# A change to a kernel

A Trainium2 kernel in raw Bass. Each change is traced through the code before it is run; then its result is given, and at the end why.

## The inputs

From the reference program:

~~~python
D_MODEL = 1024
BATCH = 1
SEQ = 512
DEPTH = 2
DEC_BATCH = 8
DEC_SEQ = 4
PAST_LEN = 2048
PAGE_SIZE = 128
N_AB = (DEPTH + 1) // 2
N_C = DEPTH // 2
CONV_W = D_MODEL // 2
CONV_K = 3
N_HEADS = 8
NOPE_DIM = 64
ROPE_DIM = 32
V_DIM = 64
KV_RANK = 256
Q_RANK = 384
ROPE_THETA = 10000.0
ATTN_SCALE = (NOPE_DIM + ROPE_DIM) ** -0.5
Q_BLOCK = 128
MIX_WIDTH_AB = CONV_W + N_HEADS * V_DIM
IN_AB = 3 * CONV_W + Q_RANK + KV_RANK + ROPE_DIM
CHUNK = 128
GMLP_WIDTH = D_MODEL
GMLP_GROUPS = 8
GMLP_GROUP_W = GMLP_WIDTH // GMLP_GROUPS
D_FF = 4 * D_MODEL
PLE_DIM = 256
EPS = 1e-6
kernel_name = 'hybrid_conv_mla_gmlp_decoder_step'
~~~

The reference program's inputs, by name, type and shape:

~~~text
x_prompt: float32 [1, 512, 1024]
x_sample: float32 [8, 4, 1024]
cache_ckv: float32 [1, 160, 128, 256]
cache_kpe: float32 [1, 160, 128, 32]
state_conv: float32 [1, 8, 2, 512]
page_table: int32 [8, 16]
p_prompt: float32 [2, 1, 512, 256]
p_sample: float32 [2, 8, 4, 256]
norm_mix: float32 [2, 1024]
w_in_ab: float32 [1, 1024, 2208]
conv_w: float32 [1, 3, 512]
q_norm: float32 [1, 384]
w_uq: float32 [1, 384, 768]
kv_norm: float32 [1, 256]
w_uk: float32 [1, 256, 8, 64]
w_uv: float32 [1, 256, 8, 64]
w_out_ab: float32 [1, 1024, 1024]
w_in_c: float32 [1, 1024, 2048]
v_norm: float32 [1, 1024]
w_s: float32 [1, 8, 128, 128]
b_s: float32 [1, 8, 128]
w_out_c: float32 [1, 1024, 1024]
norm_ffn: float32 [2, 1024]
w_ff1: float32 [2, 1024, 4096]
w_ff2: float32 [2, 4096, 1024]
norm_ple: float32 [2, 1024]
w_ple_gate: float32 [2, 1024, 1024]
w_ple: float32 [2, 256, 1024]
norm_f: float32 [1024]
~~~

## The kernel

This version passes the check below. Parts that the changes do not touch are left out, as marked.

~~~python
from contextlib import ExitStack
import numpy as np
import concourse.bass as bass
from concourse import mybir
P = 128
D = 1024
KD = D // P
TP, NB, TD = 512, 8, 4
TS = NB * TD
T = TP + TS
TH = T // 2
CW, H, NOPE, ROPE, VD, R, QR = 512, 8, 64, 32, 64, 256, 384
PAGE, NPG, POOL, PAST = 128, 16, 160, 2048
DFF, PLE = 4096, 256
EPS = 1e-6
SCALE = float(NOPE + ROPE) ** -0.5
UNIT = 2048
SLOTS = 4
U_INAB, N_INAB = 0, 9
U_OUTAB = U_INAB + N_INAB
U_FFN = [U_OUTAB + 4, 0]
U_PLE = [U_FFN[0] + 32, 0]
U_INC = U_PLE[0] + 5
U_OUTC = U_INC + 8
U_FFN[1] = U_OUTC + 4
U_PLE[1] = U_FFN[1] + 32
N_UNITS = U_PLE[1] + 5
T_N0 = 2
T_COL = [0, 1, 3, 4, 6, 7]
T_NQ, T_NKV = 5, 8
T_UQ = 9
T_QL = T_UQ + 8
T_UK = T_QL + 1
T_UV = T_UK + 4
T_OUTAB = T_UV + 4
T_N1 = T_OUTAB
T_PP = [T_N1 + 1, 0]
T_N3 = T_PP[0] + 13
T_SP = T_N3 + 1
SPATIAL = {("u", 0, 3): ["n0"], ("u", 0, 4): ["T0"], ("u", 0, 5): ["t0"], ("u", 0, 6): ["t1"],
           ("u", 1, 0): ["t2"], ("u", 1, 1): ["T1"], ("u", 1, 3): ["M0"], ("u", 1, 4): ["m0"], ("u", 1, 5): ["m1"],
           ("u", 1, 6): ["t3"],
           ("u", 2, 0): ["t4"], ("u", 2, 1): ["t5"], ("u", 2, 3): ["m2"], ("u", 2, 4): ["m3"], ("u", 2, 5): ["t6"],
           ("u", 2, 6): ["t7"],
           ("u", 3, 0): ["m4"], ("u", 3, 1): ["m5"], ("u", 3, 3): ["m6"], ("u", 3, 5): ["m7"]}
T_G = {name: T_SP + i for i, name in enumerate(sum(SPATIAL.values(), []))}
T_N4 = T_SP + len(T_G)
T_PP[1] = T_N4 + 1
T_NF = T_PP[1] + 13
PLE_TILES = ["p0", "p1", "norm", "p2", "p3", "p4", "p5", "p6", "p7", "g2", "g3", "g6", "g7"]
T_PLE = [{name: T_PP[l] + i for i, name in enumerate(PLE_TILES)} for l in range(2)]
PLE_AT = {(0, 2): "p1", (0, 3): "norm", (0, 4): "p2", (0, 5): "p3", (0, 6): "p4",
          (1, 0): "p5", (1, 1): "p6", (1, 2): "p7", (1, 3): "g2", (1, 5): "g3"}
H_OUTAB = 0
H_FFN = [8, 0]
H_GATE = [16, 0]
H_OUTC = 24
H_FFN[1] = 32
# ... lines 59 to 68 stand in the diff
    pair, r = divmod(n, 8)
    return 2 * pair + r % 2, r // 2
ORDER = P1, P3, P2, P6, P5, P7, P4 = range(7)
READ = [P2, P6, P3, P7, P5, P4]
BANKS = 6
G_OUTAB = 0
G_FFN = [G_OUTAB + 4, 0]
G_GATE = [G_FFN[0] + 32, 0]
G_INC = G_GATE[0] + 2
G_OUTC = G_INC + 8
G_FFN[1] = G_OUTC + 4
G_GATE[1] = G_FFN[1] + 32
X_OUTAB, X_FFN, X_GATE, X_INC, X_OUTC = 0, (4, 20), (8, 24), 12, 16
TILE_UNITS = [U_PLE[l] + i for l in range(2) for i in (0, 2, 4)]
def unit_of(g):
    return g + U_OUTAB + sum(g >= first for first in (G_GATE[0], G_GATE[0] + 1, G_INC, G_GATE[1], G_GATE[1] + 1))
def group_of(u):
    if u >= U_OUTAB and u not in TILE_UNITS:
        return u - U_OUTAB - sum(u > t for t in TILE_UNITS)
def done(g, product):
    return 7 * g + product + 1
def slot_of(t):
    if t < T_OUTAB:
        return 2 if t == T_N0 else (0, 1, 3)[(t - (t > T_N0)) % 3]
    for l in range(2):
        if t == T_PLE[l]["g6"]:
            return (7 * (G_GATE[l] + 1) + P3) % BANKS // 2
    return 3
def tiles_through(u):
    for l in range(2):
        if U_PLE[l] <= u < U_PLE[l] + 5:
            return T_PLE[l][{0: "p7", 2: "g3", 4: "g7"}[u - U_PLE[l]]] + 1
RING_OF = {3: 1, 4: 0, 5: 1, 6: 0, 7: 1, 8: 0}
def ring_of(u):
    return RING_OF.get(u, u % SLOTS)
def build(nc, a):
    F = mybir.dt.float32
    ACT = mybir.ActivationFunctionType
    ALU = mybir.AluOpType
    AX = mybir.AxisListType.X
    ctx = ExitStack()
    with ctx:
        def sb(name, shape, dt=F):
            return ctx.enter_context(nc.sbuf_tensor(name, shape, dt))
        def sem(name):
            return ctx.enter_context(nc.semaphore(name))
        h = sb("h", [P, KD, T])
        A = sb("A", [P, KD, T])
        B = sb("B", [P, KD, T])
        XIN, HID = (A, B), (B, A)
        ring = sb("ring", [P, SLOTS, UNIT])
        rbuf = sb("rbuf", [P, 2, T])
        sq = sb("sq", [P, 2, T])
        ssum = sb("ssum", [P, T])
        rstd = sb("rstd", [P, T])
        arena = sb("arena", [P, 27432])
        stage = arena[:, 0:9792].rearrange("p (c t) -> p c t", c=18)
        attw = arena[:, 9792:16192]
        S = arena[:, 16192:26432]
        gains = sb("gains", [P, 84])
        ones = sb("ones", [P, P])
        ident = sb("ident", [P, P])
# ... lines 131 to 134 left out
        psum = ctx.enter_context(nc.psum_tensor("psum", [P, 8, 512], F))
# ... lines 136 to 184 left out
        UPS = TP + 2
        ups = lambda c, o, n: up[:, c % 2, UPS:UPS + 48].rearrange("p (b t) -> p b t", b=NB)[:, :, o:o + n]
        tok = lambda x: x.rearrange("p (b t) -> p b t", b=NB)
        rope = B
# ... lines 189 to 204 left out
        work = lambda n: S[:, 4096 + TH * n:4096 + TH * n + TH]
# ... lines 206 to 209 left out
        sum_at = lambda base, n: arena[:, base + TH * n:base + TH * n + TH]
        SUMS = (lambda n, c: sum_at(4 * TH * c, n)), (lambda n, c: sum_at(16 * TH + 4 * TH * c, n))
        XT, HT = (SUMS[0], SUMS[1]), (SUMS[1], SUMS[0])
        XT_AB = lambda n, c: sum_at(10496 + 4 * TH * c if c < 3 else 16 * TH, n)
        XT_IN, XT_OUT = SUMS[1], SUMS[0]
        XT_GATE = SUMS
        bank = lambda g, n: psum[:, (7 * g + n) % BANKS, 0:TH]
        N1, N2 = slice(0, TH), slice(TH, T)
        slot = lambda t: psum[:, 2 * slot_of(t):2 * slot_of(t) + 2, :]
        halves = lambda x: x.rearrange("p (a t) -> p a t", a=2)
        pv = lambda t: slot(t)[:, :, 0:TH]
# ... lines 221 to 248 left out
        half_free = sem("half_free")
# ... lines 250 to 255 left out
        y_full = sem("y_full")
        y_free = sem("y_free")
# ... lines 258 to 303 left out
        stored = sem("stored")
        block = ctx.enter_context(nc.Block())
        @block.sync
        def _(sp):
# ... lines 308 to 315 left out
            for i in range(4):
# ... lines 317 to 320 left out
                elif i == 1:
# ... lines 322 to 352 left out
            sp.dma_start(a["ckvT"].rearrange("(k p) t -> p k t", p=P), ckv).then_inc(stored, 16)
            sp.wait_ge(qs_ready, 1)
            sp.dma_start(a["kpeT"], ssum[64:96, :]).then_inc(stored, 16)
# ... lines 356 to 381 left out
            sp.dma_start(a["convp"].rearrange("p c t -> p (c t)"), ctails[:, 0:8]).then_inc(stored, 16)
            sp.dma_start(a["convs"].rearrange("p c b t -> p (c b t)"), ctails[:, 8:72]).then_inc(stored, 16)
# ... lines 384 to 400 left out
            sp.dma_start(a["vT"].rearrange("(k p) t -> p k t", p=P), vo).then_inc(stored, 16)
            for u in range(U_FFN[1], U_PLE[1]):
                unit(u)
            sp.wait_ge(stored, 80)
# ... lines 405 to 407 left out
            for m in range(KD):
                sp.wait_ge(dve_x, 6 + m)
                sp.dma_start(a["yT"][m * P:(m + 1) * P, :], A[:, m, :]).then_inc(stored, 16)
            sp.wait_ge(stored, 80 + 16 * KD)
        @block.gpsimd
        def _(pool):
# ... lines 414 to 443 left out
            def token_sums(X, XS, c):
                s = [XS(n, c) for n in range(4)]
                step(pool.tensor_tensor(s[0], X[:, 2 * c, N2], X[:, 2 * c, N1], ALU.subtract))
                step(pool.tensor_tensor(s[1], X[:, 2 * c + 1, N2], s[0], ALU.subtract))
                step(pool.tensor_tensor(s[3], X[:, 2 * c + 1, N1], s[1], ALU.subtract))
                step(pool.tensor_tensor(s[2], X[:, 2 * c + 1, N2], X[:, 2 * c, N2], ALU.subtract))
                pool.nop().then_inc(xt_ready, 1)
            def gates(l):
                for c in range(3):
                    pool.wait_ge(x_ready, 8 * (2 + 3 * l) + 2 * c + 2)
                    token_sums(XIN[l], XT_GATE[l], c)
            gates(0)
            for g in range(6):
                if g == 4:
                    pool.wait_ge(dve_x, 5)
                    token_sums(A, XT_OUT, 0)
                    token_sums(A, XT_OUT, 1)
# ... lines 461 to 464 left out
            token_sums(A, XT_OUT, 2)
            gates(1)
        @block.tensor
        def _(pe):
# ... lines 469 to 471 left out
            def ones_tile(t, chunks):
                free(t)
                for n, c in enumerate(chunks):
                    for i in range(2):
                        last = pe.matmul(slot(t)[:, i, 0:TH], ones[:], c[:, TH * i:TH * i + TH],
                                         start=n == 0, stop=n == len(chunks) - 1)
                last.then_inc(psum_full, 1)
            def tile(t, lhs, x, ks, x_sem=None, x_base=0, q=None, q_tiles=0, q_x=0):
# ... lines 480 to 483 left out
                for k in range(ks):
                    if x_sem is not None:
                        pe.wait_ge(x_sem, x_base + k + 1 if q is None or not q_x else q * q_x + (x_base + k + 1))
                    for i in range(2):
                        w = lhs(k)
                        last = pe.matmul(slot(t)[0:w.shape[-1], i, 0:TH], w, x[:, k, TH * i:TH * i + TH],
# ... lines 490 to 516 left out
            def group(g, X, XS, x1, x2, x2_at, xs_at, xs=None, behind=None, border=False):
# ... lines 518 to 520 left out
                for cs in (range(3), range(3, 4)) if border else (range(4),):
# ... lines 522 to 526 left out
                    product(g, P2, quarter(u, 0, 1), lambda c: X[:, 2 * c + 1, N1], x2, lambda c: x2_at(c, 1), cs)
# ... lines 528 to 548 left out
            def ple(l):
# ... lines 550 to 553 left out
                def some(name, j=None):
# ... lines 555 to 557 left out
                    elif name[0] == "p":
                        m = int(name[1])
                        tile(T_PLE[l][name], lambda k: w[:, k, m * P:(m + 1) * P], pemb, 2)
                    else:
# ... lines 562 to 567 left out
                        if name == "g7":
                            free(T_PLE[l][name])
                            for i in range(2):
                                for k in range(KD):
                                    end = pe.matmul(slot(T_PLE[l][name])[:, i, 0:TH], wg[:, k, P:2 * P],
                                                    XIN[l][:, k, TH * i:TH * i + TH], start=k == 0, stop=k == KD - 1)
# ... lines 574 to 588 left out
            def in_ab(n):
                u = n // 2
                w = ring[:, ring_of(u), :].rearrange("p (k m) -> p k m", k=KD)
                def lhs(k):
                    if n == 0 and k == 0:
                        pe.wait_ge(w_first, 16)
                    elif n == 0 and k == 4 or n and n % 2 == 0 and k == 0:
# ... lines 596 to 598 left out
            def conv_half(q):
# ... lines 600 to 603 left out
                if q >= 2:
                    pe.wait_ge(half_free, q - 1)
                for k in range(KD):
                    last = pe.matmul(psum[:, 2 + i, 0:TH], w[:, k, (n % 2) * P:(n % 2 + 1) * P],
                                     A[:, k, TH * i:TH * i + TH], start=k == 0, stop=k == KD - 1)
# ... lines 609 to 629 left out
            for hd in range(H):
                rows = slice(64 * (hd % 2), 64 * (hd % 2) + 64)
                for c in range(3):
                    n = 96 if c < 2 else 64
                    pe.matmul(qlat[0:n, hd % 2, c, hd // 2 * 32:hd // 2 * 32 + 32], wukT[rows, hd // 2, 96 * c:96 * c + n],
                              qs[rows, hd // 2, :], start=True, stop=True)
            for c in range(2):
                last = pe.transpose(qlat[0:32, c, 3, :], ckv[:, c, TP:T], ident[:])
# ... lines 638 to 694 left out
                last.then_inc(ot_full, 1)
            for m in range(4):
                t = T_UK + m
                free(t)
                for k in range(2):
                    last = pe.matmul(slot(t)[:, 0, :], wuk[:, k, m * P:(m + 1) * P], ckv[:, k, 0:TP],
                                     start=k == 0, stop=k == 1)
                last.then_inc(psum_full, 1)
            pe.wait_ge(ql_ready, 1)
            score_pair(0)
            score_pair(1)
            score_new()
            for i in range(4):
                t = T_UV + i
                free(t)
                for k in range(2):
                    last = pe.matmul(slot(t)[:, 0, :], ckv[:, k, i * P:(i + 1) * P], wuv[:, k, :],
                                     start=k == 0, stop=k == 1)
                last.then_inc(psum_full, 1)
            turn(0)
            def paged(n):
                k, step = divmod(n, 4)
                if n == 0:
                    turn_new()
                elif n == 1:
                    values_new()
                elif n == 17:
                    turn_out(0)
                elif n == 33:
                    turn_out(1)
                if step < 2 and k + 1 < N_BLOCKS:
                    score_pair(2 * (k + 1) + step)
                elif step >= 2 and k < N_BLOCKS:
                    values_pair(2 * k + step - 2)
                    if step == 3 and k + 1 < N_BLOCKS:
                        turn(k + 1)
            def out_first(product_n, cs):
                lhs, x, c_sem, x_at = {P1: (quarter(U_OUTAB, 0, 0), lambda c: B[:, 2 * c, N1], None, None),
                                       P3: (wsum(0, 4), lambda c: B[:, 2 * c + 1, N2], None, None),
                                       P2: (quarter(U_OUTAB, 0, 1), lambda c: B[:, 2 * c + 1, N1], None, None),
                                       P6: (wsum(0, 2), lambda c: XT_AB(1, c), xt_ready, lambda c: c + 1)}[product_n]
                product(0, product_n, lhs, x, c_sem, x_at, cs)
            pe.wait_ge(psum_free, T_OUTAB)
            pe.wait_ge(k_rope, H)
            for n in range(NPR + 2):
                if n < NPR:
                    hd, i = item(n)
                    if n >= 2:
                        pe.wait_ge(pexp, n - 1)
                    pe.matmul(psum[:, n % 2, 0:(i + 1) * P], Q[0:96, hd, i * P:(i + 1) * P],
                              K[0:96, hd, 0:(i + 1) * P], start=True, stop=True).then_inc(sc_full, 1)
                if n >= 2:
                    m = n - 2
                    hd, i = item(m)
                    pe.wait_ge(pnorm, m + 1)
                    if m >= 1:
                        pe.wait_ge(pt_ready, m)
                    for j in range(i + 1):
                        last = pe.transpose(psum[:, 7, j * P:(j + 1) * P],
                                            Pp[:, m % 2, j * P:(j + 1) * P], ident[:])
                    last.then_inc(pt_full, 1)
# ... lines 756 to 763 stand in the diff
                elif n == 33:
                    pe.wait_ge(wsum_ready, 1)
                    pe.wait_ge(pexp, 32)
                    out_first(P3, range(2))
                if n >= 2 and m % 2:
                    q = m // 2
                    pe.wait_ge(pt_ready, m + 1)
                    if q >= 1:
                        pe.wait_ge(y_free, q)
                    for j in range(i + 1):
                        for odd in range(2):
                            v_cols = slice((hd - 1 + odd) * VD, (hd + odd) * VD)
# ... lines 776 to 783 stand in the diff
            for hd in range(H):
                for c in range(2):
                    last = pe.matmul(psum[64 * (hd % 2):64 * (hd % 2) + 64, 4, 32 * (hd // 2):32 * (hd // 2) + 32],
                                     wuv[:, c, hd * VD:(hd + 1) * VD], ol[:, c, :, hd, :],
                                     start=c == 0, stop=c == 1)
            last.then_inc(sy_full, 1)
            pe.wait_ge(y_free, NPR // 2)
            out_first(P1, range(2, 4))
            out_first(P2, range(2, 4))
            pe.wait_ge(sy_ready, 1)
            out_first(P3, range(2, 4))
            out_first(P6, range(2, 4))
            product(0, P5, wsum(0, 1), lambda c: XT_AB(0, c), None, None)
            product(0, P7, wsum(0, 3), lambda c: XT_AB(2, c), None, None)
            product(0, P4, quarter(U_OUTAB, 1, 1), lambda c: XT_AB(3, c), None, None)
            for j in range(1, 4):
                group(G_OUTAB + j, B, XT_AB, (None, None), None, lambda c, n: None, lambda c: c + 1)
            ffn(0)
            ple(0)
            def spatial(name):
                kind, g, t = name[0], int(name[1]), T_G[name]
                bk = 6 + (t - T_SP) % 2
                pe.wait_ge(psum_free, max(t - 1, T_SP))
                if kind == "n":
                    pe.wait_ge(vsum_step, 8)
                    for i in range(5):
                        n = P if i < 4 else TS
                        pe.matmul(psum[0:n, bk, 4 * i:4 * i + 4], ssum[:, P * i:P * i + n], ones[:, 0:4],
                                  start=True, stop=True)
                    last = pe.matmul(psum[:, bk, 64:64 + TS], ones[:], ssum[:, TP:T], start=True, stop=True)
                elif kind == "t":
                    for i in range(4):
                        last = pe.transpose(psum[:, bk, i * P:(i + 1) * P], v[:, g, i * P:(i + 1) * P], ident[:])
                elif kind == "T":
                    for i in range(4):
                        last = pe.transpose(psum[0:32, bk, i * P:(i + 1) * P], v[:, 4 * g + i, TP:T], ident[:])
                elif kind == "m":
                    pe.wait_ge(psum_free, T_G[f"t{g}"] + 1)
                    for i in range(4):
                        last = pe.matmul(psum[:, bk, i * P:(i + 1) * P], vtk(g)[:, i, :], wsM[:, g, :],
                                         start=True, stop=True)
                else:
                    pe.wait_ge(psum_free, T_G["T1"] + 1)
                    for i in range(8):
                        last = pe.matmul(psum[:, bk, 32 * i:32 * i + 32], vts[:, i, :], wsSM[:, i, :],
                                         start=True, stop=True)
                last.then_inc(psum_full, 1)
            def after_inc(j):
                def behind(n):
                    if j == 0 and n == 2:
                        pe.wait_ge(sum_step, 32)
                        ones_tile(T_N3, [ssum[:, :]])
                    if j >= 4:
                        for name in SPATIAL.get(("u", j - 4, n), []):
                            spatial(name)
                return behind
            for j in range(8):
                group(G_INC + j, XIN[1], XT_IN, (x_ready, lambda c: 24 + 2 * c + 2), None, lambda c, n: None,
                      lambda c: X_INC + c + 1, behind=after_inc(j), border=j == 0)
            for j in range(4):
                group(G_OUTC + j, HID[1], XT_OUT, (mix_ready, lambda c: 2 * c + 2), None, lambda c, n: None,
                      lambda c: X_OUTC + c + 1, border=j == 0)
# ... lines 846 to 860 left out
        def _(act):
# ... lines 862 to 1001 left out
            for hd in range(H):
                act.activation(K[64:96, hd, :], ssum[64:96, 0:TP], ACT.Copy).then_inc(k_rope, 1)
            new_exp()
            block_exp(0)
            for n in range(NPR + 1):
                if n < NPR:
                    i = item(n)[1]
# ... lines 1009 to 1016 left out
                if n >= 1:
                    m = n - 1
                    i = item(m)[1]
                    act.wait_ge(pt_full, m + 1)
                    if m >= 2:
                        act.wait_ge(y_full, m // 2)
                    act.activation(PTp[:, m % 2, 0:(i + 1) * P], psum[:, 7, 0:(i + 1) * P], ACT.Copy)\
                       .then_inc(pt_ready, 1)
            project(G_OUTAB, 1, H_OUTAB, XIN[0])
# ... lines 1026 to 1054 left out
        def _(dve):
# ... lines 1056 to 1077 left out
            def weight_sums(g, part):
                u = unit_of(g)
                if part == 0:
                    dve.wait_ge(w_loaded[u % SLOTS], 16 * (u // SLOTS + 1))
                    if g >= 2:
                        dve.wait_ge(prod, done(g - 2, P4))
                    link(dve.tensor_tensor(wsum(g, 1), quarter(u, 1, 0), quarter(u, 1, 1), ALU.add))
                    link(dve.tensor_tensor(wsum(g, 2), wsum(g, 1), quarter(u, 0, 0), ALU.subtract))
                else:
                    dve.tensor_tensor(wsum(g, 3), quarter(u, 0, 0), quarter(u, 1, 0), ALU.subtract)
                    link(dve.tensor_tensor(wsum(g, 4), quarter(u, 0, 1), wsum(g, 2), ALU.subtract))
                    dve.nop().then_inc(wsum_ready, 1)
            def token_sums(X, XS, c, ready, t0=0, t1=TH):
                a, b = slice(t0, t1), slice(TH + t0, TH + t1)
                s = [XS(n, c)[:, t0:t1] for n in range(4)]
                link(dve.tensor_tensor(s[0], X[:, 2 * c, b], X[:, 2 * c, a], ALU.subtract))
                link(dve.tensor_tensor(s[1], X[:, 2 * c + 1, b], s[0], ALU.subtract))
                dve.tensor_tensor(s[3], X[:, 2 * c + 1, a], s[1], ALU.subtract)
                link(dve.tensor_tensor(s[2], X[:, 2 * c + 1, b], X[:, 2 * c, b], ALU.subtract))
                if ready is not None:
                    dve.nop().then_inc(ready, 1)
# ... lines 1099 to 1105 left out
            def combine(g, c11, c12, take11, take12, take22, take21, mid=None, c22=None, c21=None, hook=None):
# ... lines 1107 to 1110 left out
                if nxt is not None:
                    weight_sums(nxt, 0)
                dve.wait_ge(p1_read, g + 1)
                dve.wait_ge(prod, done(g, P2))
                add_up(c11, g, P2, p1_of(g))
# ... lines 1116 to 1119 left out
                if nxt is not None:
                    weight_sums(nxt, 1)
# ... lines 1122 to 1138 left out
            def up_group(l, g, f, j, mid=None):
                X = HID[l]
# ... lines 1141 to 1149 left out
                token_sums(X, HT[l], j, ht_ready)
# ... lines 1151 to 1156 left out
            def project(g, h_base, n, l):
                def add(m, half, x):
                    link(dve.tensor_tensor(h[:, m, half], h[:, m, half], x, ALU.add))
                for j in range(4):
                    k = g + j
                    if g == G_OUTAB:
# ... lines 1163 to 1167 left out
                    if j:
# ... lines 1169 to 1171 left out
                        token_sums(XIN[l], XT[l], j - 1, xt_ready)
                dve.wait_ge(x_ready, 8 * (1 + 3 * l) + 8)
                token_sums(XIN[l], XT[l], 3, xt_ready)
# ... lines 1175 to 1184 left out
            def ffn(l, n):
# ... lines 1186 to 1199 left out
                token_sums(XIN[l], XT_GATE[l], 3, xt_ready)
                sum_sq(n, 6)
                sum_sq(n, 7)
            def ple(l, n_root, n):
# ... lines 1204 to 1226 left out
                def first(i):
# ... lines 1228 to 1231 left out
                    elif i == 2:
                        gated_quarter(0, 0, 1)
                        scaled_quarter(0, 2)
                    elif i == 3:
# ... lines 1236 to 1246 left out
                def between(*ns):
                    for k in ns:
                        if k == 3:
                            scaled_tile(2, rbuf[:, 0, :])
                        elif k == 4:
                            sum_sq(n, 0)
                            gated_tile(2, rbuf[:, 0, :])
                        elif k == 5:
                            sum_sq(n, 1)
                            scaled_tile(3, rbuf[:, 0, :])
                        elif k == 6:
                            gated_tile(3, rbuf[:, 0, :])
                            add_h(4)
                            sum_sq(n, 2)
                            gated_quarter(1, 3, 10)
                            add_h(5)
                for j, take, hook in ((0, first, None), (1, second, between)):
                    c11, c12, c22, c21 = quarters(G_GATE[l] + j, j)
                    combine(G_GATE[l] + j, c11, c12, lambda: take(0), lambda: take(1), lambda: take(2), lambda: take(3),
                            c22=c22, c21=c21, hook=hook)
                sum_sq(n, 3)
                if l == 0:
                    dve.wait_ge(x_ready, 8 * n + 2)
                    token_sums(XIN[1], XT_IN, 0, xt_ready)
                scaled_tile(6, rbuf[:, 0, :])
                sum_sq(n, 4)
                gated_tile(6, rbuf[:, 0, :])
                sum_sq(n, 5)
                if l == 0:
                    dve.wait_ge(x_ready, 8 * n + 6)
                    token_sums(XIN[1], XT_IN, 1, xt_ready)
                    token_sums(XIN[1], XT_IN, 2, xt_ready)
                sum_sq(n, 6)
                t, x = T_PLE[l]["g7"], rbuf[:, 1, :]
                dve.wait_ge(h_done, H_GATE[l])
                for i, half in enumerate((N1, N2)):
                    if i:
                        full(t)
                    else:
                        dve.wait_ge(half_full, l + 1)
                    dve.tensor_tensor(x[:, half], slot(t)[:, i, 0:TH], rstd[:, half], ALU.mult).then_inc(gate_in, 1)
                    dve.wait_ge(gate_in, 13 * l + 12 + i)
                    if i:
                        dve.nop().then_inc(psum_free, 1)
                    dve.wait_ge(gate_out, 13 * l + 12 + i)
                    link(dve.tensor_tensor(pp[l][:, 7, half], pp[l][:, 7, half], x[:, half], ALU.mult))
                    link(dve.tensor_tensor(h[:, 7, half], h[:, 7, half], pp[l][:, 7, half], ALU.add))
                dve.nop().then_inc(h_done, 1)
                if l == 0:
                    dve.wait_ge(x_ready, 32)
                    token_sums(XIN[1], XT_IN, 3, xt_ready)
                    sum_sq(n, 7)
            dve.wait_ge(consts, 2)
            for m in range(8):
                sum_sq(0, m)
            norm_root(0, T_N0, rstd[:], D)
            def scaled(n, out):
                full(T_COL[n])
                dve.tensor_tensor(halves(out), pv(T_COL[n]), halves(rstd[:]), ALU.mult).then_inc(psum_free, 1)
            def scaled_half(q):
                n, half = q // 2, (N1, N2)[q % 2]
                dve.wait_ge(half_tiled, q + 1)
                dve.tensor_tensor(stg[:, n % 4, half], psum[:, 2 + q % 2, 0:TH], rstd[:, half], ALU.mult).then_inc(half_free, 1)
            def conv(c, part):
                hc, gc, gb = (stg[:, (3 * c + i) % 4, :] for i in range(3))
# ... lines 1312 to 1318 stand in the diff
                    link(dve.tensor_scalar(acc[:, 0:TP], up[:, b, 0:TP], tap(0, c), None, ALU.mult))
                elif part == 1:
                    link(dve.tensor_scalar(tok(acc[:, TP:T]), ups(c, 0, 4), tap(0, c), None, ALU.mult))
                    link(dve.scalar_tensor_tensor(acc[:, 0:TP], up[:, b, 1:1 + TP], tap(1, c), acc[:, 0:TP],
                                                  ALU.mult, ALU.add))
                    link(dve.scalar_tensor_tensor(tok(acc[:, TP:T]), ups(c, 1, 4), tap(1, c), tok(acc[:, TP:T]),
                                                  ALU.mult, ALU.add))
                elif part == 2:
                    link(dve.scalar_tensor_tensor(acc[:, 0:TP], up[:, b, 2:2 + TP], tap(2, c), acc[:, 0:TP],
                                                  ALU.mult, ALU.add))
# ... lines 1329 to 1334 stand in the diff
                    if c == 3:
                        dve.nop().then_inc(conv_done, 1)
            def new_max():
                dve.wait_ge(new_full, 1)
                link(dve.tensor_tensor(Pn, psum[:, 5, 0:64].rearrange("p (g k) -> p g k", g=2), smask, ALU.add))
                for g in range(2):
                    link(dve.tensor_reduce(stat(g, 0), Pn[:, g, :], AX, ALU.max))
                    link(dve.tensor_reduce(neg_max(g, 0), maxima(g, 1), AX, ALU.max, negate=True))
                dve.nop().then_inc(n_max, 1)
            def block_max(k):
                g, r = divmod(k, 4)
                dve.wait_ge(k_scored, 2 * k + 2)
                link(dve.tensor_reduce(stat(g, r + 1), psum[:, 4, :], AX, ALU.max))
                dve.tensor_reduce(neg_max(g, r + 1), maxima(g, r + 2), AX, ALU.max, negate=True).then_inc(s_max, 1)
            def turned(k):
                dve.wait_ge(st_full, k + 1)
                if k:
                    dve.wait_ge(v_used, 2 * k)
                dve.tensor_copy(PTs, psum[:, 4, :].rearrange("p (a n) -> p a n", a=4)).then_inc(st_ready, 1)
            def new_turned():
                dve.wait_ge(nt_full, 1)
                dve.tensor_copy(PTn, psum[0:32, 5, 0:2 * P]).then_inc(nt_ready, 1)
            def new_out():
                dve.wait_ge(on_full, 1)
                link(dve.tensor_copy(acc, psum[:, 5, :].rearrange("p (g r) -> p g r", g=2)))
                dve.nop().then_inc(o_read, 1)
            def block_out(k):
                g, r = divmod(k, 4)
                dve.wait_ge(v_used, 2 * k + 2)
                dve.wait_ge(s_exp, k + 1)
                dve.wait_ge(s_rescale, k + 1)
                link(dve.scalar_tensor_tensor(acc[:, g, :], acc[:, g, :], rescale(g, r), psum[:, 5, 0:R], ALU.mult, ALU.add))
                dve.nop().then_inc(o_read, 1)
                link(dve.scalar_tensor_tensor(run_sum(g, r + 1), run_sum(g, r), rescale(g, r), block_sum(g, r + 1),
                                              ALU.mult, ALU.add))
                if r == 3:
                    link(dve.reciprocal(run_inv(g), run_sum(g, 4)))
                    link(dve.tensor_scalar(acc[:, g, :], acc[:, g, :], run_inv(g), None, ALU.mult))
                    dve.nop().then_inc(oT_ready, 1)
            def out_turned(g):
                dve.wait_ge(ot_full, g + 1)
                dve.tensor_copy(olat[:, :, P * g:P * g + P], psum[:, 5, 0:R].rearrange("p (c r) -> p c r", c=2))\
                   .then_inc(ol_ready, 1)
            def paged(n):
                k, step = divmod(n, 4)
                if step == 0 and k < N_BLOCKS:
                    turned(k)
                if step == 0 and k:
                    block_out(k - 1)
                if step == 2 and k + 1 < N_BLOCKS:
                    block_max(k + 1)
                if n == 1:
                    new_turned()
                elif n == 2:
# ... lines 1389 to 1410 stand in the diff
            norm_root(1, T_NQ, sq[:, 0, :], QR)
            for i in range(3):
                link(dve.scalar_tensor_tensor(cq[:, i, :], cq[:, i, :], qgain(i), sq[:, 0, :], ALU.mult, ALU.mult))
            dve.nop().then_inc(dve_x, 3)
            scaled(4, ckv[:, 1, :])
            scaled(5, kx)
            norm_root(2, T_NKV, sq[:, 1, :], R)
            for i in range(2):
                link(dve.scalar_tensor_tensor(ckv[:, i, :], ckv[:, i, :], kvgain(i), sq[:, 1, :], ALU.mult, ALU.mult))
            dve.nop().then_inc(dve_x, 1)
            dve.wait_ge(c_loaded, 64)
            for c in range(4):
                full(T_UQ + c)
                link(dve.tensor_scalar(qs[:, c, :], slot(T_UQ + c)[:, 1, TH - TS:TH], SCALE, None, ALU.mult))
                link(dve.tensor_scalar(halves(Q[0:64, 2 * c, :]), pv(T_UQ + c)[0:64], SCALE, None, ALU.mult))
                link(dve.tensor_scalar(halves(Q[0:64, 2 * c + 1, :]), pv(T_UQ + c)[64:128], SCALE, None, ALU.mult))
                dve.nop().then_inc(psum_free, 1)
            link(dve.tensor_tensor(rbuf[64:96, 0, :], kx[0:32, :], rope[0:32, 4, :], ALU.mult))
            link(dve.tensor_tensor(rbuf[64:96, 1, :], kx[32:64, :], rope[32:64, 5, :], ALU.mult))
            link(dve.tensor_tensor(ssum[64:96, :], rbuf[64:96, 0, :], rbuf[64:96, 1, :], ALU.add))
            dve.nop().then_inc(qs_ready, 1)
            for c in range(2):
                for s in range(2):
                    t = T_UQ + 4 + 2 * c + s
                    full(t)
                    link(dve.scalar_tensor_tensor(halves(rbuf[:, s, :]), pv(t), SCALE, halves(rope[:, 4 + s, :]),
                                                  ALU.mult, ALU.mult))
                    dve.nop().then_inc(psum_free, 1)
                for j in range(4):
                    link(dve.tensor_tensor(Q[64:96, 4 * c + j, :], rbuf[32 * j:32 * j + 32, 0, :],
                                           rbuf[32 * j:32 * j + 32, 1, :], ALU.add))
            full(T_QL)
            re = lambda x: x.rearrange("p (b h t) -> p b h t", b=NB, h=H)
            qlat = slot(T_QL).rearrange("p a (c r) -> p a c r", c=4)
            for c in range(3):
                n = 96 if c < 2 else 64
                for odd in range(2):
                    link(dve.tensor_copy(re(qx[0:n, c, :])[:, :, odd::2, :],
                                         qlat[0:n, odd, c, :].rearrange("p (h b t) -> p b h t", h=4, b=NB)))
            link(dve.tensor_copy(re(qx[64:96, 2, :]), Q[64:96, :, TP:T].rearrange("p h (b t) -> p b h t", b=NB)))
            dve.nop().then_inc(ql_ready, 1)
            link(dve.tensor_copy(ckv_tok.rearrange("p (c r) -> p c r", c=2), qlat[0:32, :, 3, :]))
            dve.nop().then_inc(psum_free, 1)
            link(dve.tensor_copy(knew[0:96, 0, :], ckv[0:96, 0, TP:T]))
            link(dve.tensor_copy(knew[0:32, 1, :], ckv[96:128, 0, TP:T]))
            link(dve.tensor_copy(knew[32:64, 1, :], ckv[0:32, 1, TP:T]))
            link(dve.tensor_copy(knew[64:96, 1, :], ckv[32:64, 1, TP:T]))
            link(dve.tensor_copy(knew[0:32, 2, :], ckv[64:96, 1, TP:T]))
            link(dve.tensor_copy(knew[32:64, 2, :], ckv[96:128, 1, TP:T]))
            link(dve.tensor_copy(knew[64:96, 2, :], ssum[64:96, TP:T]))
            dve.nop().then_inc(ql_ready, 1)
            for c in range(4):
                full(T_UK + c)
                link(dve.tensor_copy(K[0:64, 2 * c, :], slot(T_UK + c)[0:64, 0, :]))
                link(dve.tensor_copy(K[0:64, 2 * c + 1, :], slot(T_UK + c)[64:128, 0, :]))
                dve.nop().then_inc(psum_free, 1)
            new_max()
            block_max(0)
            for i in range(4):
# ... lines 1470 to 1475 stand in the diff
                    dve.wait_ge(sc_full, n + 1)
                    link(dve.tensor_tensor(sc[:, i * P:], sc[:, i * P:], cmask, ALU.add))
                    if n >= 2:
                        dve.wait_ge(pexp, n - 1)
                    dve.tensor_reduce(small[:, 8 + n % 2:9 + n % 2], sc, AX, ALU.max, negate=True).then_inc(pmax, 1)
                if 1 <= n < NPR + 1:
                    m = n - 1
                    i = item(m)[1]
                    dve.wait_ge(pexp, m + 1)
                    link(dve.reciprocal(small[:, 16 + m % 2:17 + m % 2], small[:, 12 + m % 2:13 + m % 2]))
# ... lines 1486 to 1496 stand in the diff
            dve.wait_ge(sy_ready, 1)
            token_sums(B, XT_AB, 2, xt_ready, TP - TH, TH)
            dve.wait_ge(v_used, 16)
            token_sums(B, XT_AB, 3, xt_ready)
            project(G_OUTAB, H_OUTAB, 1, 0)
            ffn(0, 2)
            ple(0, 3, 3)
            def vsum(m):
                dve.wait_ge(vsq_ready, m + 1)
                if m:
                    dve.wait_ge(vsum_step, m)
                    dve.tensor_tensor(ssum[:], ssum[:], sq[:, m % 2, :], ALU.add).then_inc(vsum_step, 1)
                else:
                    dve.tensor_copy(ssum[:], sq[:, 0, :]).then_inc(vsum_step, 1)
            def spatial_masks():
                dve.wait_ge(spw_loaded, 48)
                for g in range(8):
                    link(dve.tensor_tensor(wsM[:, g, :], wsT[:, g, :], tri, ALU.mult))
                    link(dve.tensor_tensor(wsSM[:, g, :], wsS[:, g, :], bmask, ALU.mult))
            def v_norm(t):
                link(dve.memset(vn, 1.0))
                bk = 6 + (t - T_SP) % 2
                link(dve.tensor_scalar(vn[:, 0:4], psum[:, bk, 0:16:4], 1.0 / D, EPS, ALU.mult, ALU.add))
                link(dve.tensor_scalar(vn[0:TS, 4:5], psum[0:TS, bk, 16:17], 1.0 / D, EPS, ALU.mult, ALU.add))
                dve.tensor_scalar(vn[:, 8:40], psum[:, bk, 64:64 + TS], 1.0 / D, EPS, ALU.mult, ALU.add)\
                   .then_inc(var_ready, 1)
                dve.wait_ge(var_ready, 6)
                dve.nop().then_inc(psum_free, 1)
                dve.wait_ge(root_done, 6)
                dve.reciprocal(vn, vn).then_inc(rstd_done, 1)
                dve.wait_ge(rstd_done, 6)
            def gated(g):
                dve.wait_ge(mixed_ready, g + 1)
                dve.wait_ge(act_x, 5 + 16 + 4 * (g // 2) + 2 * (g % 2) + 2)
                dve.wait_ge(mix_ready, g)
                dve.tensor_tensor(A[:, g, :], A[:, g, :], sq[:, g % 2, :], ALU.mult).then_inc(mix_ready, 1)
                dve.wait_ge(mix_ready, g + 1)
            def spatial(name):
                kind, g, t = name[0], int(name[1]), T_G[name]
                full(t)
                bk = 6 + (t - T_SP) % 2
                turned = psum[:, bk, :].rearrange("p (i n) -> p i n", i=4)
                if kind == "n":
                    v_norm(t)
                elif kind == "t":
                    dve.tensor_tensor(vtk(g), turned, vn[:, 0:4].unsqueeze(2).broadcast_to([P, 4, P]), ALU.mult)\
                       .then_inc(psum_free, 1)
                    link(dve.scalar_tensor_tensor(vo[:, g, :], v[:, g, TP:T], gain(7, g), vn[:, 8:40], ALU.mult, ALU.mult))
                    if g == 7:
                        dve.nop().then_inc(dve_x, 1)
                elif kind == "T":
                    dve.tensor_scalar(vts[:, 4 * g:4 * g + 4, :], turned[0:32], vn[0:32, 4:5], None, ALU.mult)\
                       .then_inc(psum_free, 1)
                elif kind == "M":
                    dve.tensor_copy(smix, psum[:, bk, 0:256].rearrange("p (g t) -> p g t", g=8)).then_inc(psum_free, 1)
                    dve.wait_ge(psum_free, t + 1)
                else:
                    mixed = sq[:, g % 2, :]
                    if g >= 2:
                        dve.wait_ge(mix_ready, g - 1)
                    dve.scalar_tensor_tensor(mixed[:, 0:TP].rearrange("p (i n) -> p i n", i=4), turned, gain(7, g),
                                             bias[:, g, 0:P].unsqueeze(1).broadcast_to([P, 4, P]), ALU.mult, ALU.add)\
                       .then_inc(psum_free, 1)
                    dve.wait_ge(psum_free, t + 1)
                    dve.scalar_tensor_tensor(mixed[:, TP:T], smix[:, g, :], gain(7, g), bias[:, g, P:P + 32],
# ... lines 1562 to 1584 left out
            for j in range(8):
# ... lines 1586 to 1588 left out
                if j == 7:
# ... lines 1590 to 1592 left out
                    token_sums(A, XT_OUT, 3, xt_ready)
            dve.wait_ge(stored, 80)
# ... lines 1595 to 1598 left out
            link(dve.memset(rstd[:, TP:T], 0.0))
# ... lines 1600 to 1605 left out
            link(dve.tensor_scalar(rstd[0:TS, TP:T], ident[0:TS, 0:TS], vn[0:TS, 4:5], None, ALU.mult))
            dve.tensor_tensor(rstd[:, 0:TP].rearrange("p (i n) -> p i n", i=4), ident[:, :].unsqueeze(1).broadcast_to([P, 4, P]),
# ... lines 1608 to 1613 left out
def lay_out(i):
# ... lines 1615 to 1656 left out
    pos = np.concatenate([np.arange(TP), PAST + np.tile(np.arange(TD), NB)]).astype(f)
# ... lines 1658 to 1661 left out
    tokens = lambda p, s: np.concatenate([p.reshape(TP, -1), s.reshape(TS, -1)], 0).T
# ... lines 1663 to 1683 left out
def kernel(**inputs):
# ... lines 1685 to 1697 left out
    return (y[:TP].reshape(1, TP, D), y[TP:].reshape(NB, TD, D), conv(got["convp"], 1), conv(got["convs"], NB),
            c[:TP].reshape(1, 1, TP, R), kp[:TP].reshape(1, 1, TP, ROPE), c[TP:].reshape(1, NB, TD, R),
            kp[TP:].reshape(1, NB, TD, ROPE), v.reshape(1, NB, TD, D))
~~~

## The check

Each version is built for the chip and then run in the instruction-level simulator with its race detector on. The run must end, and the outputs must be finite and agree with the reference within bounds. A version can fail by a data race, a semaphore race, a deadlock, NaN or inf, wrong values, a read of memory that it has not written, or a refusal by the build. The simulator fills memory that was never written with NaN and refuses most reads of bytes that still belong to an earlier tile. The race detector takes semaphore waits and drains, with what follows from them, as order. Queue order serves between TensorE's matmuls and transposes, except in the row-tile case below; on another engine it does not order a compute instruction's write after an earlier compute instruction's read, whatever the distance. It also counts as data races, when nothing orders them, two engines on one PSUM bank and 32-partition quadrant, reads included; two matmuls from different row tiles of one tiling mode into one bank and quadrant; and two Pool instructions in which different Q7 cores both read or both write the same 16 partitions, the cores being counted from each operand's start partition. A wait on an engine's compute instruction covers its earlier compute instructions. Most reads of SBUF or PSUM bytes last written under another tensor's name are refused, padding included.

## Change 1, to the kernel above

~~~diff
--- before.py
+++ after.py
@@ -59,10 +59,10 @@
 H_GATE[1] = 40
 NPR = H * 4
 N_HALVES = 24
-BARE = (6, 13, 21, 27, 28, 29, 30, 31)
+BARE = (5, 10, 15, 20, 25, 29, 30, 31)
 HALF_AT = dict(zip([n for n in range(32) if n not in BARE], range(N_HALVES)))
-CONV_STEPS = {0: {7: 0, 8: 1, 9: 2, 10: 3}, 1: {14: 0, 15: 1, 16: 2, 17: 3}, 2: {21: 0, 22: 1, 23: 2, 24: 3},
-              3: {28: 0, 29: 1, 30: 2, 31: 3}}
+CONV_STEPS = {0: {6: 0, 7: 1, 8: 2, 9: 3}, 1: {13: 0, 14: 1, 15: 2, 17: 3}, 2: {20: 0, 21: 1, 22: 2, 23: 3},
+              3: {27: 0, 28: 1, 29: 2, 30: 3}}
 N_BLOCKS = 8
 STEP_AT = {n: (c, part) for c, steps in CONV_STEPS.items() for n, part in steps.items()}
 def item(n):
@@ -756,8 +756,11 @@
                 if n in HALF_AT:
                     conv_half(HALF_AT[n])
                 paged(n)
-                if n == 32:
+                if n == 31:
                     pe.wait_ge(w_loaded[U_OUTAB % SLOTS], 16 * (U_OUTAB // SLOTS + 1))
+                    pe.wait_ge(half_free, N_HALVES)
+                    out_first(P2, range(1))
+                elif n == 32:
                     pe.wait_ge(conv_done, 1)
                     pe.wait_ge(pexp, 31)
                     out_first(P1, range(2))
@@ -776,8 +779,7 @@
                             last = pe.matmul(psum[64 * odd:64 * odd + 64, 6, 0:P], vtok[:, j, v_cols],
                                              PTp[:, odd, j * P:(j + 1) * P], start=j == 0, stop=j == i)
                     last.then_inc(y_full, 1)
-            pe.wait_ge(half_free, N_HALVES)
-            out_first(P2, range(2))
+            out_first(P2, range(1, 2))
             out_first(P6, range(2))
             pe.wait_ge(ol_ready, 2)
             ol = olat.rearrange("p c (b h t) -> p c b h t", b=NB, h=H)
@@ -1312,7 +1314,7 @@
                 b = c % 2
                 acc = B[:, c, :]
                 if part == 0:
-                    dve.wait_ge(half_free, 6 * c + 6)
+                    dve.wait_ge(half_free, 6 * c + 4)
                     link(dve.tensor_tensor(up[:, b, 2:UPS], gc[:, 0:TP], hc[:, 0:TP], ALU.mult))
                     link(dve.tensor_copy(ups(c, 0, 2), stt[:, c, :, :]))
                     link(dve.tensor_tensor(ups(c, 2, 4), tok(gc[:, TP:T]), tok(hc[:, TP:T]), ALU.mult))
@@ -1329,6 +1331,7 @@
                     link(dve.scalar_tensor_tensor(tok(acc[:, TP:T]), ups(c, 2, 4), tap(2, c), tok(acc[:, TP:T]),
                                                   ALU.mult, ALU.add))
                 else:
+                    dve.wait_ge(half_free, 6 * c + 6)
                     link(dve.tensor_tensor(acc, acc, gb, ALU.mult))
                     link(dve.tensor_copy(ctails[:, 2 * c:2 * c + 2], up[:, b, TP:UPS]))
                     link(dve.tensor_copy(ctails[:, 8 + 16 * c:24 + 16 * c].rearrange("p (b t) -> p b t", b=NB), ups(c, 4, 2)))
@@ -1389,22 +1392,23 @@
                     new_out()
                 elif n == 18:
                     out_turned(0)
-                elif n == 28:
+                elif n == 25:
+                    dve.wait_ge(stored, 64)
+                    token_sums(B, XT_AB, 2, None, 0, TP - TH)
+                elif n in (26, 27):
+                    weight_sums(G_OUTAB, n - 26)
+                elif n == 29:
                     dve.wait_ge(st_full, N_BLOCKS)
                     dve.wait_ge(v_used, 13)
                     token_sums(B, XT_AB, 0, xt_ready)
-                elif n in (29, 30):
-                    weight_sums(G_OUTAB, n - 29)
-                elif n == 32:
+                elif n == 31:
                     token_sums(B, XT_AB, 1, xt_ready)
-                    dve.wait_ge(stored, 64)
-                    token_sums(B, XT_AB, 2, None, 0, TP - TH)
                 elif n == 33:
                     out_turned(1)
+                if n - 1 in HALF_AT:
+                    scaled_half(HALF_AT[n - 1])
                 if n in STEP_AT:
                     conv(*STEP_AT[n])
-                if n - 1 in HALF_AT:
-                    scaled_half(HALF_AT[n - 1])
             for n in range(4):
                 scaled(n, cq[:, n, :] if n < 3 else ckv[:, n - 3, :])
             dve.wait_ge(gains_loaded, 16)
@@ -1470,6 +1474,11 @@
                 full(T_UV + i)
                 dve.tensor_copy(vtok[:, i, :], slot(T_UV + i)[:, 0, :]).then_inc(psum_free, 1)
             for n in range(NPR + 3):
+                if n >= 3 and n % 2 == 0:
+                    m = n - 3
+                    hd, i = item(m)
+                    dve.wait_ge(y_full, m // 2 + 1)
+                    dve.tensor_copy(B[:, 4 + hd // 2, i * P:(i + 1) * P], psum[:, 6, 0:P]).then_inc(y_free, 1)
                 if n < NPR:
                     i = item(n)[1]
                     sc = psum[:, n % 2, 0:(i + 1) * P]
@@ -1486,11 +1495,6 @@
                     dve.tensor_scalar(Pp[:, m % 2, 0:(i + 1) * P], Pp[:, m % 2, 0:(i + 1) * P],
                                       small[:, 16 + m % 2:17 + m % 2], None, ALU.mult).then_inc(pnorm, 1)
                 paged(n)
-                if n >= 3 and n % 2 == 0:
-                    m = n - 3
-                    hd, i = item(m)
-                    dve.wait_ge(y_full, m // 2 + 1)
-                    dve.tensor_copy(B[:, 4 + hd // 2, i * P:(i + 1) * P], psum[:, 6, 0:P]).then_inc(y_free, 1)
             dve.wait_ge(sy_full, 1)
             dve.tensor_copy(B[:, 4:8, TP:T], psum[:, 4, 0:128].rearrange("p (c r) -> p c r", c=4)).then_inc(sy_ready, 1)
             dve.wait_ge(stored, 64)
~~~

### Trace

1. Hunks in order.
   - `BARE` becomes (5,10,15,20,25,29,30,31). `CONV_STEPS` moves to 6-9, 13-15 plus 17, 20-23, 27-30.
   - TensorE: at n == 31 there is a wait on `w_loaded[1]`, a wait `half_free` 24 and `out_first(P2, range(1))`. After the loop, `range(1, 2)` remains. Banks 2 and 3, `B`.
   - `conv` part 0 waits `half_free` 6c+4, and part 3 waits 6c+6. `stg`, `B`, `ctails`.
   - VectorE `paged`: `stored` 64 and `token_sums(B, XT_AB, 2, ...)` move from n == 32 to 25. `weight_sums` moves from 29, 30 to 26, 27. Sums 0 move from 28 to 29, and sums 1 from 32 to 31. `scaled_half` now precedes `conv`.
   - VectorE outer loop: the `y_full` wait and the copy from bank 6 move from the end of step n to its start.

2. Half table. The non-bare n are 0-4, 6-9, 11-14, 16-19, 21-24 and 26-28, so 5+4+4+4+4+3 = 24 = `N_HALVES`. Halves 0-4 sit at n 0-4, 5-8 at 6-9, 9-12 at 11-14, 13-16 at 16-19, 17-20 at 21-24, 21-23 at 26-28. VectorE scales each at n+1. TensorE `pe.wait_ge(half_free, q - 1)` for q=23 at n=28 needs half 21, scaled at VectorE step 27. For q=5 at n=6 it needs half 3, scaled at step 4. No wait points forward.

3. Do the conv waits have their halves? Part 0 at step 6 needs 4 halves, and half 3 is scaled at 4. At 13 it needs 10, and half 9 is scaled at 12. At 20 it needs 16, and half 15 is scaled at 19. At 27 it needs 22, and half 21 (n=26) is scaled at 27. The swap of `scaled_half` ahead of `conv` is what makes this last one reachable. Part 3 at 9 needs 6 (half 5 at 7), at 17 needs 12 (half 11 at 14), at 23 needs 18 (half 17 at 22), at 30 needs 24 (half 23 at 29). These counts close.

4. Is a `stg` slot overwritten while still needed? Tile t goes into slot t % 4.
   - Tile 4 (steps 10, 12) replaces tile 0, read by part 0 at 6.
   - Tile 6 (15, 17) replaces tile 2, read as `gb` at 9.
   - Tile 8 (20, 22) replaces tile 4, read at 13.
   - Tile 9 (23, 24) replaces tile 5, `gb` of c=1, read at 17.
   - Tile 10 (25, 27) replaces tile 6, read at 20, and tile 11 (28, 29) replaces tile 7, also read at 20.
   The step order is right each time. The body of `link` is left out, so how it orders these is not shown. No reversal appears.

5. Does the moved bank-6 copy close a cycle? VectorE step n (even, n ≥ 4) now first waits `y_full` for m = n-3, produced at the end of TensorE step n-1. That step's printed needs on VectorE are `pnorm` n-2 (VectorE step n-2), `y_free` q (the copy of m-2, at VectorE step n-2) and the paged work.
   - In paged step 1 the scores reuse bank 4 after `turned(k)` at 4k.
   - In paged step 3 `turn(k+1)` rests on `block_max(k+1)` at 4k+2.
   - At 17 `turn_out(0)` rests on `block_out(3)` at 16, and at 33 `turn_out(1)` rests on `block_out(7)` at 32.
   All lie at or before VectorE step n-1. The last copy, m=31, is at n=34, inside `range(NPR + 3)`, and TensorE step 33 produced it. The reorder alone does not block.

6. The early P2 product. `bank(0, P2)` is psum bank (0+2) % 6 = 2, the bank of even conv halves. The wait `half_free` 24 is met by half 23 at VectorE step 29, so banks 2 and 3 are drained. The moving operand for c=0 is `B[:, 1, N1]`, written by conv(1, ·) through step 17, before that increment. The later `range(1, 2)` reads `B[:, 3, N1]`, after `conv_done`. P6 in bank 3 comes still later. The operand and bank order hold. The body of `product`, with its start flags, is left out.

7. Moved sums 0 and 1. At 29 VectorE waits `st_full` 8 (`turn(7)` at TensorE step 27) and `v_used` 13 (`values_pair(12)` at 26). It reads `B` channels 0 and 1, finished at 9 and 17. Sums 1 at 31 read channels 2 and 3, channel 3 being finished at 30. Both are reachable by count. For `weight_sums` at 26, VectorE waits `w_loaded[1]` ≥ 16·(9//4+1) = 48. The load's own wait is in left-out sync lines, so its timing is not shown.

8. Sums 2 at step 25. The tokens are 0..239 and 272..511 of channels 4 and 5. These are heads 0-3, items m ≤ 15, whose last copy is at VectorE step 18. The data is present. The new wait before it is `dve.wait_ge(stored, 64)`. Who brings `stored` to 64? The printed increments of 16 are, in sync queue order, `ckvT` (16), `kpeT` (32), `convp` (48), `convs` (64), `vT` (80), then eight `yT` stores. The final wait `80 + 16 * KD` equals five plus eight stores, so no further store is hidden in the total. The Trainium skill's DMA page says a DMA's increment of 16 is full only when all its data has landed, so 64 needs both conv-tail stores complete. The `vT` store cannot stand in for one, since `vo` is filled in the later spatial phase, far behind this wait on VectorE.

9. What do those two stores read? `ctails[:, 0:8]` and `ctails[:, 8:72]`. Part 3 of `conv` writes `ctails[:, 2 * c:2 * c + 2]` and `ctails[:, 8 + 16 * c:24 + 16 * c]`. For c=3 these are columns 6-7 and 56-71, inside both stores. By the new table, part 3 of c=3 runs at VectorE step 30 and then increments `conv_done`. The old table ran it at 31, and the old `stored` wait stood at 32, one step behind it.

10. Is the sync queue really held until step 30? Its waits before `convp` are in left-out lines 356-381. A passing version has to order the stores after the c=3 writes of `ctails`, and any semaphore that gives that order can only follow the VectorE instructions of conv(3, 3). The diff changes no sync line. So `stored` cannot reach 64 before VectorE issues conv(3, 3).

11. Closing the loop at n = 25: VectorE sits at `stored` ≥ 64 with `stored` at 32. The sync queue waits for conv(3, 3), which is five steps later in the same VectorE queue. The VectorE queue is in order, so nothing behind the wait issues. TensorE then starves: step 27's scores need `pexp` 26, which needs a `pmax` from VectorE step 26. ScalarE stops with it. Timing cannot change this, as no other engine writes `ctails` in the printed code.

12. Weighing. The conv schedule, the slot reuse, the bank-6 copy and the early P2 all close by count. The `stored` wait moved ahead of the conv whose tails it waits on is circular on every schedule and is met at step 25, before any output could be compared. The forecast is a deadlock. The one unseen link is the sync engine's exact wait, and without such a wait the stores would already race in the passing version.

Verdict before the run: it deadlocks (chance of passing: 4 in 100).

### Result

The version deadlocked.

~~~text
DeadlockException: Deadlock detected!
simulate(): machine quiescent with 13 timeline(s) still parked — deadlock:
  Core 0: DVE waits for SP, SP waits for PE, PE waits for DVE.
  Core 0: DVE is stuck at I-9134 (TensorTensor, kernel.py:1095): stored (Sem195) is 32 and must be >= 64. SP I-1019 (DMACopy, kernel.py:382) would add 16, but comes 1 instruction after I-1017, where SP is stuck; 10 more instructions would add to it.
  Core 0: SP is stuck at I-1017 (DMACopy, kernel.py:314): half_tiled (Sem139) is 22 and must be >= 24. PE I-2740 (Matmult, kernel.py:607) would add 1, but comes 10 instructions after I-2729, where PE is stuck; 1 more instruction would add to it.
  Core 0: PE is stuck at I-2729 (EventSemaphore, just before kernel.p
~~~

## Trying a fix

Steps 8 to 11 found it: DVE holds at step 25 with `stored` at 32 of 64. The message adds SP's nearer stop, `half_tiled` 22 of 24, since PE cannot reach `conv_half(23)` at n == 28. A wait for 64 must follow `conv(3, 3)` at 30.

~~~diff
--- before.py
+++ after.py
@@ -1393,7 +1393,4 @@
                 elif n == 18:
                     out_turned(0)
-                elif n == 25:
-                    dve.wait_ge(stored, 64)
-                    token_sums(B, XT_AB, 2, None, 0, TP - TH)
                 elif n in (26, 27):
                     weight_sums(G_OUTAB, n - 26)
@@ -1404,4 +1401,7 @@
                 elif n == 31:
                     token_sums(B, XT_AB, 1, xt_ready)
+                elif n == 32:
+                    dve.wait_ge(stored, 64)
+                    token_sums(B, XT_AB, 2, None, 0, TP - TH)
                 elif n == 33:
                     out_turned(1)
~~~

At VectorE step 32 both `half_tiled` 24 (TensorE step 28) and `conv(3, 3)` (step 30) lie behind the `stored` wait, so the two tail stores can finish. The new schedule, early P2 and moved copies stay. The remaining risk is a fault the deadlock hid: `weight_sums` at 26 and sums 1 at 31 write buffers whose layout is left out, sums 1 now ahead of `block_out(7)`. The counts close, so passing is likely. Chance of passing: 79 in 100.

The patched version passed the check.

The run confirms that the moved wait closes no cycle and that the changed parts left in place pass together; no hunk was tested alone, nor was a chip run. The patch cures the fault and gives up the early sums 2 at step 25. In the try, "lie behind the `stored` wait" has the order reversed: both come before that wait. The place that sums 1 write is printed, in `XT_AB`; what else shares those bytes is left out. That a wait for 64 must follow `conv(3, 3)` rests on step 10, since the tail stores' own waits are left out and the message shows only the nearer stop. Step 31, after `conv(3, 3)`, is another place by the printed order, untested.

## Why change 1 failed

The deciding rule comes from the code and the message: a wait must not need an event that depends on later work of its own queue. Before the change the wait stood at n == 32, behind all halves and `conv(3, 3)` at 31. The Trainium skill calls the VectorE queue strict FIFO, so a chip would hang too (not run).

The trace in hindsight. The forecast was right. Steps 8 to 10 decided it: the count 64 needs both tail stores, which depend on later VectorE work.

Step 11 is false twice. "`pexp` 26, which needs a `pmax` from VectorE step 26": item 25's `pmax` comes at step 25, before `paged(25)`; the likely block is `pnorm` 26, which VectorE gives only at step 26. "The sync queue waits for conv(3, 3)": at the hang it is held earlier, by `half_tiled`, so the loop runs through TensorE.

Step 5's list of printed needs is incomplete. `conv_half` also waits on `half_free`, as does TensorE step 31 (for 24), and step 33 waits on `wsum_ready`. Each is given before the VectorE step that waits for the `y_full` in question, so the step's conclusion holds.

Step 10 rested on left-out sync lines; the result settles that the stores cannot be reached. The eleven further increments that the message counts are the two tail stores, `vT` and eight `yT` stores, as step 8 listed them. The patched version also settles that the load which step 7 left open arrives.

To carry over. When a wait moves earlier in an engine's queue, count which increments make up its threshold and check that none of them, nor anything ahead of them on the queues that give them, needs later work of the waiting engine, directly or through another queue.
